# A change to a kernel

A Trainium2 kernel in raw Bass. Each change is traced through the code before it is run; then its result is given, and at the end why.

## The inputs

From the reference program:

~~~python
D_MODEL = 1024
BATCH = 1
SEQ = 256
DEPTH = 2
PLE_DIM = 256
N_MIXERS = 2
N_EVEN = (DEPTH + 1) // 2
N_ODD = DEPTH // 2
DH = 64
N_HEADS = D_MODEL // (2 * DH)
QK_WIDTH = N_HEADS * 2 * DH
V_WIDTH = N_HEADS * 2 * DH
QKV_WIDTH = 2 * QK_WIDTH + V_WIDTH
ATTN_SCALE = 1.0 / math.sqrt(DH)
ROPE_THETA = 10000.0
Q_BLOCK = 128
POOL_WINDOWS = (2, 4, 8, 16)
N_GROUPS = len(POOL_WINDOWS)
GROUP_W = D_MODEL // N_GROUPS
D_FF = 2816
N_EXPERTS = 8
TOP_K = 2
D_FF_EXPERT = 3584
RMS_EPS = 1e-6
kernel_name = "hybrid_diffattn_pool_moe_ple"
_drawn_inputs = setup_inputs
def setup_inputs(seed: int = 0) -> dict:
    key = jax.random.key(seed)
    ks = iter(jax.random.split(key, 40))
    f32 = jnp.float32
    def w(shape, fan_in):
        return jax.random.normal(next(ks), shape, f32) * (fan_in ** -0.5)
    def gain(shape):
        return 1.0 + 0.02 * jax.random.normal(next(ks), shape, f32)
    return {
        "x": jax.random.normal(next(ks), (BATCH, SEQ, D_MODEL), f32),
        "p": jax.random.normal(next(ks), (DEPTH, BATCH, SEQ, PLE_DIM), f32),
        "norm_mix": gain((DEPTH, D_MODEL)),
        "norm_ffn": gain((DEPTH, D_MODEL)),
        "norm_ple": gain((DEPTH, D_MODEL)),
        "attn_w_qkv": w((N_EVEN, D_MODEL, QKV_WIDTH), D_MODEL),
        "attn_w_o": w((N_EVEN, V_WIDTH, D_MODEL), V_WIDTH),
        "attn_q_norm": gain((N_EVEN, DH)),
        "attn_k_norm": gain((N_EVEN, DH)),
        "attn_lambda_q1": 0.1 * jax.random.normal(next(ks), (N_EVEN, DH), f32),
        "attn_lambda_k1": 0.1 * jax.random.normal(next(ks), (N_EVEN, DH), f32),
        "attn_lambda_q2": 0.1 * jax.random.normal(next(ks), (N_EVEN, DH), f32),
        "attn_lambda_k2": 0.1 * jax.random.normal(next(ks), (N_EVEN, DH), f32),
        "attn_subln": gain((N_EVEN, 2 * DH)),
        "pool_w": w((N_ODD, N_GROUPS, GROUP_W, GROUP_W), GROUP_W),
        "pool_b": 0.02 * jax.random.normal(next(ks), (N_ODD, N_GROUPS, GROUP_W), f32),
        "pool_scale": 1.0 + 0.1 * jax.random.normal(next(ks), (N_ODD, D_MODEL), f32),
        "ffn_w_gate": w((N_EVEN, D_MODEL, D_FF), D_MODEL),
        "ffn_w_up": w((N_EVEN, D_MODEL, D_FF), D_MODEL),
        "ffn_w_down": w((N_EVEN, D_FF, D_MODEL), D_FF),
        "moe_router": w((N_ODD, D_MODEL, N_EXPERTS), D_MODEL),
        "moe_w_gate": w((N_ODD, N_EXPERTS, D_MODEL, D_FF_EXPERT), D_MODEL),
        "moe_w_up": w((N_ODD, N_EXPERTS, D_MODEL, D_FF_EXPERT), D_MODEL),
        "moe_w_down": w((N_ODD, N_EXPERTS, D_FF_EXPERT, D_MODEL), D_FF_EXPERT),
        "ple_w_proj": w((DEPTH, PLE_DIM, D_MODEL), PLE_DIM),
        "ple_w_gate": w((DEPTH, D_MODEL, D_MODEL), D_MODEL),
    }
def setup_inputs(seed=0):
    import zlib
    import numpy as np
    out = dict(_drawn_inputs(seed))
    spreads = {}
    factors = {'norm_ple': 200.0,
     'attn_q_norm': 2.793,
     'attn_lambda_q1': 2.957,
     'attn_lambda_k1': 6.682,
     'attn_subln': 3.013,
     'pool_b': 19.354,
     'norm_ffn': 3.566,
     'attn_lambda_k2': 3.128,
     'pool_scale': 3.483}
    for name, (base, spread) in spreads.items():
        noise = np.random.default_rng([zlib.crc32(name.encode()), seed]).standard_normal(out[name].shape)
        drawn = base * np.exp(spread * noise) if base else spread * noise
        out[name] = __import__('jax').numpy.asarray(drawn.astype(out[name].dtype))
    for name, factor in factors.items():
        out[name] = (out[name] * factor).astype(out[name].dtype)
    return out
~~~

## The kernel

This version passes the check below. Parts that the changes do not touch are left out, as marked.

~~~python
from contextlib import ExitStack
import concourse.bass as bass
from concourse import mybir
F32 = mybir.dt.float32
BF16 = mybir.dt.bfloat16
F32R = mybir.dt.float32r
I32 = mybir.dt.int32
U32 = mybir.dt.uint32
ALU = mybir.AluOpType
ACT = mybir.ActivationFunctionType
AX_X = mybir.AxisListType.X
P = 128
SEQ = 256
TT = SEQ // P
D = 1024
KD = D // P
DH = 64
HEADS = D // (2 * DH)
SUB = 2 * HEADS
NE = 8
FF = 2816
FE = 3584
PLE = 256
EPS = 1e-6
LAM_INIT = 0.2
SCALE = DH ** -0.5
MASKED = -1e30
UNIT = 2048
RAW = 7
SPLIT = 3
AHEAD = 2
U_QKV = 0
U_WO = 12
SHARED = range(2, 16)
U_FFN = 16
JF = FF // 256
U_PLE0 = U_FFN + 3 * JF
U_POOL = U_PLE0 + 5
U_MOE = U_POOL + 1
FB = FE // 512
PER_EXPERT = 6 * FB
U_TURN = U_MOE + PER_EXPERT - 2
U_WIDE = U_MOE + 9
EXTRA = 3
SLOTS = P
def trunk(nc, dram):
    ctx = ExitStack()
    with ctx:
        def sb(name, shape, dt=F32):
            return ctx.enter_context(nc.sbuf_tensor(name, shape, dt))
        def sem(name):
            return ctx.enter_context(nc.semaphore(name))
        raw = sb("raw", [P, RAW, UNIT])
        w_hi = sb("w_hi", [P, SPLIT, UNIT], F32R)
        w_lo = sb("w_lo", [P, SPLIT, UNIT], F32R)
        resid = sb("resid", [P, TT, D])
        xs = sb("xs", [P, TT, D])
        a_hi = sb("a_hi", [P, UNIT], F32R)
        a_lo = sb("a_lo", [P, UNIT], F32R)
        wide = sb("wide", [P, 6144])
        h_t_hi = sb("h_t_hi", [P, 512], F32R)
        h_t_lo = sb("h_t_lo", [P, 512], F32R)
        xe_hi = sb("xe_hi", [P, D], F32R)
        xe_lo = sb("xe_lo", [P, D], F32R)
        y_hi = sb("y_hi", [P, D], F32R)
        y_lo = sb("y_lo", [P, D], F32R)
        tmp = sb("tmp", [P, UNIT])
        p_t_hi = sb("p_t_hi", [P, 2, 512], F32R)
        p_t_lo = sb("p_t_lo", [P, 2, 512], F32R)
        ident = sb("ident", [P, P])
        ones = sb("ones", [P, P])
        ones16 = sb("ones16", [P, P], BF16)
        before = sb("before", [P, P], BF16)
        causal = sb("causal", [P, P])
        iota_slot = sb("iota_slot", [P, SLOTS])
        iota_expert = sb("iota_expert", [P, NE])
        rope = sb("rope", [P, TT, 2, DH // 2])
        qk_gain = sb("qk_gain", [P, 2, DH])
        rope_g = sb("rope_g", [P, 2, TT, 4, DH // 2])
        lam_sum = sb("lam_sum", [P, 2])
        neg_lam = sb("neg_lam", [P, 1])
        sub_gain = sb("sub_gain", [P, 1])
        minus_half = sb("minus_half", [P, 16])
        mean_sq = sb("mean_sq", [P, 96])
        rstd = sb("rstd", [P, 96])
        smax = sb("smax", [P, 3, 4])
        esum = sb("esum", [P, 3, 4])
        inv_count = sb("inv_count", [P, 16])
        router = sb("router", [P, KD * NE])
        router_hi = sb("router_hi", [P, KD * NE + P - NE], F32R)
# ... lines 91 to 104 left out
        ps = ctx.enter_context(nc.psum_tensor("ps", [P, 8, 512], F32))
# ... lines 106 to 124 left out
        sig = [tmp[:, 1024:1536], tmp[:, 1536:2048]]
        landed = [sem(f"landed{i}") for i in range(RAW)]
        extra_landed = [sem(f"extra_landed{i}") for i in range(EXTRA)]
        (hi_ready, lo_ready, shared_ready, unit_used,
         x_landed, p_landed, gain_landed0, gain_landed1, small_landed, scale_landed, bias_landed, consts_ready,
         dve_chain, pool_chain, tile0_used, counts_inverted, bands_ready, mixer_scaled,
         p_transposed, p_hi_ready, p_lo_ready,
         squares_ready, mean_ready, rstd_ready, xs_ready, xs_transposed, xt_hi_ready, xt_lo_ready,
         resid_ready, block_copied,
         rope_g_ready, qk_squares, qk_mean, qk_rstd, qk_normed, qk_half, qk_rotated, qk_transposed, qk_t_copied,
# ... lines 135 to 138 left out
         silu_ready, hidden_ready, hidden_transposed, ht_hi_ready, ht_lo_ready, sig_ready, projected,
         pooled, pool_hi, pool_lo,
         router_hi_ready, router_lo_ready, routed, logits_t_ready, logits_ready, gap_ready, gap_exp, mask_ready, counted, more_ready,
         rows_hi, rows_lo, rows_lo0,
# ... lines 143 to 147 left out
         p_transposed p_hi_ready p_lo_ready
         squares_ready mean_ready rstd_ready xs_ready xs_transposed xt_hi_ready xt_lo_ready
         resid_ready block_copied
         rope_g_ready qk_squares qk_mean qk_rstd qk_normed qk_half qk_rotated qk_transposed qk_t_copied
# ... lines 152 to 155 left out
         silu_ready hidden_ready hidden_transposed ht_hi_ready ht_lo_ready sig_ready projected
         pooled pool_hi pool_lo
         router_hi_ready router_lo_ready routed logits_t_ready logits_ready gap_ready gap_exp mask_ready counted more_ready
         rows_hi rows_lo rows_lo0
         pick_ready gathered xe_hi_ready xe_lo_ready pick_transposed pick_t_copied
         y_hi_ready y_lo_ready scattered added stored""".split())
        gain_landed = [gain_landed0, gain_landed1]
        def in_wide(u):
            return U_WIDE <= u < U_WIDE + EXTRA
        def ring(u):
            return u if u < U_WIDE else u - EXTRA
        def raw_slot(u):
            if in_wide(u):
                at = (2 * D, 4 * D, 0)[u - U_WIDE]
                return wide[:, at:at + UNIT]
            return raw[:, ring(u) % RAW, :]
        def load_wait(eng, u, k=0):
            if in_wide(u):
                eng.wait_ge(extra_landed[u - U_WIDE], 16)
            else:
                eng.wait_ge(landed[ring(u) % RAW], 16 * (ring(u) // RAW + 1) + 16 * (PER_EXPERT // RAW) * k)
        def split_hi(u, k=0):
            load_wait(nc.scalar, u, k)
            if u == U_POOL:
                nc.scalar.wait_ge(mixer_scaled, 2)
            if u >= SPLIT:
                nc.scalar.wait_ge(unit_used, u - SPLIT + 1 + PER_EXPERT * k)
            nc.scalar.activation(w_hi[:, u % SPLIT, :], raw_slot(u), ACT.Copy).then_inc(hi_ready, 1)
        def split_lo(u, k=0):
            nc.vector.wait_ge(hi_ready, u + 1 + PER_EXPERT * k)
            n = UNIT // 2 if u in SHARED else UNIT
            nc.vector.tensor_tensor(w_lo[:, u % SPLIT, 0:n], raw_slot(u)[:, 0:n], w_hi[:, u % SPLIT, 0:n].bitcast(F32),
                                    ALU.subtract).then_inc(lo_ready, 1)
        def share_lo(u):
            nc.gpsimd.wait_ge(hi_ready, u + 1)
            n = UNIT // 2
            nc.gpsimd.tensor_tensor(w_lo[:, u % SPLIT, n:], raw_slot(u)[:, n:], w_hi[:, u % SPLIT, n:].bitcast(F32),
                                    ALU.subtract).then_inc(shared_ready, 1)
        def split_wait(eng, u, k=0):
            eng.wait_ge(lo_ready, u + 1 + PER_EXPERT * k)
            if u in SHARED:
                eng.wait_ge(shared_ready, u - SHARED[0] + 1)
        def load(eng, u, view, k=0):
            dst = raw_slot(u).rearrange("p (c n) -> p c n", c=view.shape[1])
            if in_wide(u):
                if u < U_WIDE + 2:
                    eng.wait_ge(pooled, 1)
                else:
                    eng.wait_ge(xs_ready, 20)
                eng.dma_start(dst, view).then_inc(extra_landed[u - U_WIDE], 16)
                return
            if u >= RAW:
                before_it = ring(u) - RAW
                split_wait(eng, before_it if before_it < U_WIDE else before_it + EXTRA, k)
            eng.dma_start(dst, view).then_inc(landed[ring(u) % RAW], 16)
        def product(out, x, w, first, last):
            nc.tensor.matmul(out, x[0], w[0], start=first, stop=False)
            nc.tensor.matmul(out, x[0], w[1], start=False, stop=False)
            return nc.tensor.matmul(out, x[1], w[0], start=False, stop=last)
        def weights(u, c, n0, n, width):
            at = c * width + n0
            return w_hi[:, u % SPLIT, at:at + n], w_lo[:, u % SPLIT, at:at + n]
        def acts(c, tt):
            at = c * SEQ + tt * P
            return a_hi[:, at:at + P], a_lo[:, at:at + P]
        block = ctx.enter_context(nc.Block())
        @block.sync
        def _(sp):
            def chunks(w, c0, c, n0, n):
                return w.rearrange("(c p) n -> p c n", p=P)[:, c0:c0 + c, n0:n0 + n]
            sp.dma_start(resid[:, :, :], dram["x"][0].rearrange("(t p) d -> p t d", p=P)).then_inc(x_landed, 16)
            sp.dma_start(gain_bc[0], dram["norm_mix"][0].partition_broadcast(P)).then_inc(gain_landed0, 16)
            u = U_QKV
            for nb in range(6):
                for half in range(2):
                    load(sp, u, chunks(dram["attn_w_qkv"][0], 4 * half, 4, 512 * nb, 512))
                    u += 1
            def load_gain(n):
                if n >= 3:
                    sp.wait_ge(xs_ready, 4 * (n - 1))
                name = ("norm_mix", "norm_ffn", "norm_ple")[n % 3]
                sp.dma_start(gain_bc[n % 2], dram[name][n // 3].partition_broadcast(P)).then_inc(gain_landed[n % 2], 16)
            for nb in range(2):
                for half in range(2):
                    load(sp, u, chunks(dram["attn_w_o"][0], 4 * half, 4, 512 * nb, 512))
                    u += 1
            wg, wu, wd = (dram[n][0] for n in ("ffn_w_gate", "ffn_w_up", "ffn_w_down"))
            for j in range(JF):
                if j == 2:
                    sp.wait_ge(o_transposed, 4)
                    load_gain(1)
                    load_gain(2)
                    sp.dma_start(scale_bc, dram["pool_scale"][0].partition_broadcast(P)).then_inc(scale_landed, 16)
                    sp.dma_start(bias_row, dram["pool_b"][0].rearrange("g e -> (g e)").unsqueeze(0)).then_inc(bias_landed, 16)
                if j == 5:
                    load_gain(3)
                for w in (wg, wu):
                    load(sp, u, chunks(w, 0, KD, 256 * j, 256))
                    u += 1
                if j:
                    load(sp, u, chunks(wd, 2 * (j - 1), 2, 0, D))
                    u += 1
            load(sp, u, chunks(wd, 2 * (JF - 1), 2, 0, D))
            u += 1
            def load_ple(layer, u, k=0):
                load(sp, u, chunks(dram["ple_w_proj"][layer], 0, 2, 0, D), k)
                for n in range(4):
                    load(sp, u + 1 + n, chunks(dram["ple_w_gate"][layer], 4 * (n % 2), 4, 512 * (n // 2), 512), k)
            load_ple(0, u)
            load(sp, U_POOL, dram["pool_w"][0].rearrange("g (c p) e -> p (g c) e", p=P))
            ge, ue, de = (dram[n][0] for n in ("moe_w_gate", "moe_w_up", "moe_w_down"))
            def expert_rows(w, e, c0, c, n0, n):
                m = w.rearrange("e (c p) n -> e p c n", p=P)[bass.ds(e, 1), :, c0:c0 + c, n0:n0 + n]
                return m.rearrange("a p c n -> (a p) c n")
            def load_expert(e, e_before, u, k, first=False):
                for f in range(FB):
                    if first and f == 1:
                        load_gain(4)
                    if first and f == 4:
                        split_wait(sp, U_WIDE + 2)
                        load_gain(5)
                    for w in (ge, ue):
                        for half in range(2):
                            load(sp, u, expert_rows(w, e, 4 * half, 4, 512 * f, 512), k)
                            u += 1
                    if f or not first:
                        for half in range(2):
                            load(sp, u, expert_rows(de, e if f else e_before, 4 * ((f - 1) % FB) + 2 * half, 2, 0, D), k)
                            u += 1
            load_expert(0, None, U_MOE, 0, first=True)
            with sp.Fori(1, NE) as it:
                load_expert(it, it - 1, U_TURN, it - 1)
            sp.wait_ge(more_ready, 1)
            extra = sp.value_load(more[0:1, 0:1], min_val=0, max_val=NE)
            with sp.If(extra > 0):
                load_expert(0, NE - 1, U_TURN, NE - 1)
                with sp.Fori(1, NE) as it:
                    load_expert(it, it - 1, U_TURN, it + (NE - 1))
            turns = extra + (NE - 1)
            for half in range(2):
                load(sp, U_TURN + half, expert_rows(de, NE - 1, 4 * (FB - 1) + 2 * half, 2, 0, D), turns)
            load_ple(1, U_TURN + 2, turns)
            out = dram["out"][0].rearrange("(t p) d -> p t d", p=P)
            for n in range(4):
                half, tt = n // 2, n % 2
                sp.wait_ge(resid_ready, 4 * 4 + n + 1)
                cols = slice(512 * half, 512 * half + 512)
                sp.dma_start(out[:, tt, cols], resid[:, tt, cols]).then_inc(stored, 16)
            sp.wait_ge(stored, 64)
        def dense_group(j):
            return U_FFN if j == 0 else U_FFN - 1 + 3 * j
        def dense_down(j):
            return U_PLE0 - 1 if j == JF - 1 else dense_group(j + 1) + 2
        def turn_unit(t0, f):
            return U_TURN + PER_EXPERT * (t0 - 1) + 6 * f + (2 if t0 == 0 and f == 0 else 0)
        XT_OF = {0: 0, 1: 1, 2: 2, 4: 3, 5: 4}
        NORM_BANKS = {n: (3, 4, 5, 6) if n == 5 else (4, 5, 6, 7) for n in XT_OF}
        PROJ_BANKS = ((0, 1, 2, 3), (0, 1, 2, 7))
        GATE_BANKS = ((4, 5, 6, 7), (3, 4, 5, 6))
        MEANS_AT = (3, 4, 7, 8)
        ROTATE_AT = (4, 5, 8, 9)
        WO_BANKS = ((1, 4), (2, 5))
        BUFS = 3
        RESID_TILE = {1: (3, 4), 2: (2, 4), 3: (3, 4), 4: (2, 4)}
        xs_flat = xs[:, :, :].rearrange("p t n -> p (t n)")
        def quarter(a, tt, b):
            return a[:, :].rearrange("p (c s) -> p c s", c=KD)[:, 4 * b:4 * b + 4, tt * P:(tt + 1) * P]
        def bank4(bank):
            return ps[:, bank, :].rearrange("p (c s) -> p c s", c=4)
        def pool_half(y, a, g):
            return (y if g < 2 else a)[:, 512 * (g % 2):512 * (g % 2) + 512]
        HEAD_TILES = TT * HEADS
        def keys_of(i):
            return P * (i // HEADS + 1)
        @block.tensor
        def _(pe):
            def unit(u, k=0):
                split_wait(pe, u, k)
            def transpose_norm(n):
                k = XT_OF[n]
                for q in range(4):
                    tt, b = q // 2, q % 2
                    pe.wait_ge(xs_ready, 4 * n + q + 1)
                    for c in range(4):
                        last = nc.tensor.transpose(ps[:, NORM_BANKS[n][q], c * P:(c + 1) * P],
                                                   xs[:, tt, (4 * b + c) * P:(4 * b + c + 1) * P], ident[:, :])
                    last.then_inc(xs_transposed, 1)
            def tile512(u, half, bank, tt):
                for c in range(4):
                    last = product(ps[:, bank, :], acts(4 * half + c, tt), weights(u, c, 0, 512, 512),
                                   half == 0 and c == 0, half == 1 and c == 3)
                return last
            def block512(u, half, banks, k=0, norm=None, early=False):
                unit(u, k)
                for tt in range(TT):
                    if norm is not None:
                        pe.wait_ge(xt_lo_ready, 4 * XT_OF[norm] + 2 * tt + half + 1)
                    last = tile512(u, half, banks[tt], tt)
                    if early and tt == 0:
                        last.then_inc(tile0_used, 1)
                last.then_inc(unit_used, 1)
            def project(layer, tt, u):
                for half in range(2):
                    for c in range(2):
                        at = c * SEQ + tt * P
                        last = product(ps[:, PROJ_BANKS[layer][2 * tt + half], :],
                                       (p_t_hi[:, layer, at:at + P], p_t_lo[:, layer, at:at + P]),
                                       weights(u, c, 512 * half, 512, D), c == 0, c == 1)
                return last
            def gates(layer, u, k=0):
                for n in range(4):
                    half = n // 2
                    block512(u + n, n % 2, GATE_BANKS[layer][2 * half:2 * half + 2], k,
                             norm=3 * layer + 2 if n < 2 else None, early=n == 3)
            def transpose_qk(s):
                pe.wait_ge(qk_rotated, 2 * (s + 1))
                pe.wait_ge(block_copied, 8)
                for pair in range(4):
                    if s == 1:
                        pe.wait_ge(qk_t_copied, pair + 1)
                    for h in (2 * pair, 2 * pair + 1):
                        for tt in range(TT):
                            at = (h % 2) * SEQ + tt * P
                            last = nc.tensor.transpose(ps[:, 4 + pair, at:at + P],
                                                       qkv[:, tt, s * D + h * P:s * D + (h + 1) * P], ident[:, :])
                    last.then_inc(qk_transposed, 1)
            pe.wait_ge(consts_ready, 1)
            transpose_norm(0)
            for nb in range(6):
# ... lines 385 to 390 left out
                for half in range(2):
                    block512(U_QKV + 2 * nb + half, half, (2 * (nb % 4), 2 * (nb % 4) + 1), norm=0 if nb == 0 else None)
                if nb == 1:
                    pe.wait_ge(xt_lo_ready, 4)
# ... lines 395 to 404 left out
            def score(i, c):
                qt, h, nk = i // HEADS, i % HEADS, keys_of(i)
                at, rows = 256 * c, slice(DH * c, DH * c + DH)
                nc.tensor.matmul(ps[:, i % BUFS, at:at + nk], q_t[rows, h, qt * P:(qt + 1) * P],
                                 qkv[rows, 0:qt + 1, h * P:(h + 1) * P], start=True, stop=False)
                return nc.tensor.matmul(ps[:, i % BUFS, at + nk - P:at + nk], ident[:, :], causal[:, :],
                                        start=False, stop=True)
            pe.wait_ge(block_copied, 12)
            for i in range(HEAD_TILES + 8):
# ... lines 414 to 464 left out
            for n in range(3):
                tile512(U_WO + n, n % 2, WO_BANKS[n // 2][1], 1).then_inc(unit_used, 1)
            block512(U_WO + 3, 1, WO_BANKS[1], early=True)
            def transpose_hidden(g, k=0):
                pe.wait_ge(hidden_ready, g + 1 + FB * k)
                if g:
                    pe.wait_ge(ht_lo_ready, g + FB * k)
                for n in range(4):
                    src = (n % 2) * 256 + (n // 2) * P if g < JF else n * P
                    last = nc.tensor.transpose(ps[:, 2, n * P:(n + 1) * P], hidden[:, src:src + P], ident[:, :])
                last.then_inc(hidden_transposed, 1)
# ... lines 476 to 516 left out
            for q in range(4):
                cols = slice(512 * (q % 2), 512 * (q % 2) + 512)
                nc.tensor.matmul(ps[:, q, :], ones[0:1, :], bias_row[:, cols], start=True, stop=False)
            pe.wait_ge(bands_ready, 1)
            for g in range(4):
# ... lines 522 to 524 left out
                for c in (2 * g, 2 * g + 1):
                    at = SEQ * (c % 2)
                    first, own = slice(c * P, (c + 1) * P), slice(D + c * P, D + (c + 1) * P)
                    nc.tensor.matmul(ps[:, 4 + g, at:at + SEQ], a_hi[:, first], band_hi[:, g, :], start=True, stop=False)
                    nc.tensor.matmul(ps[:, 4 + g, at:at + SEQ], a_lo[:, first], band_hi[:, g, :], start=False, stop=False)
                    nc.tensor.matmul(ps[:, 4 + g, at:at + 16], a_hi[:, first], band_lo[:, g, :], start=False, stop=False)
                    nc.tensor.matmul(ps[:, 4 + g, at:at + SEQ], a_hi[:, own], band_own[:, g, :], start=False, stop=False)
                    last = nc.tensor.matmul(ps[:, 4 + g, at:at + SEQ], a_lo[:, own], band_own[:, g, :],
                                            start=False, stop=True)
                last.then_inc(pooled, 1)
            unit(U_POOL)
            for tt in range(TT):
                for g in range(4):
                    if tt == 0:
                        pe.wait_ge(pool_lo, g + 1)
                    at = 256 * (g % 2)
                    x = (y_hi, y_lo) if g < 2 else (a_hi, a_lo)
                    for c in range(2):
                        xc = slice((2 * (g % 2) + c) * SEQ + tt * P, (2 * (g % 2) + c) * SEQ + (tt + 1) * P)
                        last = product(ps[:, 2 * tt + g // 2, at:at + 256], (x[0][:, xc], x[1][:, xc]),
                                       weights(U_POOL, 2 * g + c, 0, 256, 256), False, g % 2 == 1 and c == 1)
                if tt == 0:
                    last.then_inc(tile0_used, 1)
# ... lines 548 to 550 left out
            for b in range(2):
                for tt in range(TT):
                    pe.wait_ge(xt_lo_ready, 4 * XT_OF[4] + 2 * tt + b + 1)
                for c in range(4 * b, 4 * b + 4):
                    x = a_hi[:, c * SEQ:(c + 1) * SEQ], a_lo[:, c * SEQ:(c + 1) * SEQ]
                    r = slice(NE * c, NE * c + P)
                    nc.tensor.matmul(ps[:, 0, 0:SEQ], router_hi[:, r], x[0], start=c == 0, stop=False)
                    nc.tensor.matmul(ps[:, 0, 0:SEQ], router_hi[:, r], x[1], start=False, stop=False)
                    last = nc.tensor.matmul(ps[:, 0, 0:SEQ], router_lo[:, r], x[0], start=False, stop=c == KD - 1)
            last.then_inc(routed, 1)
            pe.wait_ge(logits_t_ready, 1)
# ... lines 562 to 565 left out
            pe.wait_ge(mask_ready, 1)
            nc.tensor.matmul(ps[:, 1, 0:8], before[:, :], mask[:, 0, :], start=True, stop=True)
            nc.tensor.matmul(ps[:, 1, 8:16], before[:, :], mask[:, 1, :], start=True, stop=False)
            nc.tensor.matmul(ps[:, 1, 8:16], ones16[:, :], mask[:, 0, :], start=False, stop=True)
            nc.tensor.matmul(ps[:, 1, 16:24], ones16[:, :], mask[:, 2, :], start=True, stop=True).then_inc(counted, 1)
            def gather(t0, k=0):
                pe.wait_ge(pick_ready, t0 + 1 + k)
                if t0 >= 2:
                    pe.wait_ge(added, 4 * (t0 - 1 + k))
                for c in range(KD):
                    for tt in range(TT):
                        last = nc.tensor.matmul(ps[:, 5 + c // 4, (c % 4) * P:(c % 4 + 1) * P],
                                                xs[:, tt, c * P:(c + 1) * P],
                                                pick[:, tt * SLOTS:(tt + 1) * SLOTS], start=tt == 0, stop=tt == TT - 1)
                    if c % 4 == 3:
                        last.then_inc(gathered, 1)
            def scatter(q, t, k=0):
                pe.wait_ge(y_lo_ready, t + 1 + k)
                pe.wait_ge(pick_t_copied, t + 1 + k)
                if q < 2:
                    pe.wait_ge(xe_lo_ready, 2 * (t + 2 + k))
                else:
                    pe.wait_ge(added, 4 * (t + k) + q - 1)
                tt, half = q // 2, q % 2
                for y, stop in ((y_hi, False), (y_lo, True)):
                    last = nc.tensor.matmul(ps[:, 5 + q % 2, :], pick_t[:, tt * P:(tt + 1) * P],
                                            y[:, 512 * half:512 * half + 512], start=not stop, stop=stop)
                last.then_inc(scattered, 1)
            def down(u, f, half, g, k=0):
                unit(u, k)
                pe.wait_ge(ht_lo_ready, g + 1 + FB * k)
                for n in range(2):
                    for c in range(2):
                        at = (2 * half + c) * P
                        last = product(ps[:, 3 + n, :], (h_t_hi[:, at:at + P], h_t_lo[:, at:at + P]),
                                       weights(u, c, 512 * n, 512, D), f == 0 and half == 0 and c == 0,
                                       f == FB - 1 and half == 1 and c == 1)
                last.then_inc(unit_used, 1)
            def turn(t0, k=0):
                for f in range(FB):
                    u, g = turn_unit(t0, f), JF + FB * t0 + f
                    for n, freed in ((0, silu_ready), (1, hidden_ready)):
                        for half in range(2):
# ... lines 609 to 611 left out
                            if half == 0:
                                pe.wait_ge(freed, g + FB * k)
                            for c in range(4):
                                at = (4 * half + c) * P
# ... lines 616 to 622 left out
                    if f == 2:
# ... lines 624 to 628 left out
                        last.then_inc(pick_transposed, 1)
                    if f == FB - 1:
                        gather(t0 + 1, k)
                    if f or t0:
                        if f == 1 and t0:
                            pe.wait_ge(y_lo_ready, t0 + k)
                        for half in range(2):
                            down(u, (f - 1) % FB, half, g - 1, k)
                            u += 1
                    if f == 1 and t0:
# ... lines 639 to 645 left out
            turns = extra + (NE - 1)
            with pe.Fori(1, turns + 1) as it:
                turn(1, it - 1)
            for half in range(2):
                down(U_TURN + half, FB - 1, half, JF + FB - 1, turns)
            unit(U_TURN + 2, turns)
            pe.wait_ge(pick_t_copied, turns + 1)
            project(1, 0, U_TURN + 2)
            for q in range(4):
                scatter(q, 0, turns)
            project(1, 1, U_TURN + 2).then_inc(unit_used, 1)
            transpose_norm(5)
            gates(1, U_TURN + 3, turns)
        @block.scalar
        def _(act):
            def used(u, k=0):
                act.wait_ge(unit_used, u + 1 + PER_EXPERT * k)
            def square_norm(n, tiles=range(TT)):
                for tt in tiles:
                    if 1 <= n <= 4:
                        act.wait_ge(resid_ready, 4 * (n - 1) + RESID_TILE[n][tt])
                    nc.scalar.activation(xs[:, tt, :], resid[:, tt, :], ACT.Square,
                                         accum_out=mean_sq[:, tt:tt + 1]).then_inc(squares_ready, 1)
            def transposed_hi(n):
                for q in range(4):
                    tt, b = q // 2, q % 2
                    act.wait_ge(xs_transposed, 4 * XT_OF[n] + q + 1)
                    nc.scalar.activation(quarter(a_hi, tt, b), bank4(NORM_BANKS[n][q]), ACT.Copy).then_inc(xt_hi_ready, 1)
            def sigmoids(layer, n, u, k=0):
                for tt in range(TT):
                    q = 2 * n + tt
                    if n == 1 and tt == 0:
                        act.wait_ge(tile0_used, 3 if layer == 0 else 5)
                    else:
                        used(u, k)
                    if q >= 2:
                        act.wait_ge(resid_ready, 8 * (layer + 1) + q - 1)
                    if layer == 0 and q == 0:
                        act.wait_ge(bands_ready, 1)
                    nc.scalar.activation(sig[tt], ps[:, GATE_BANKS[layer][q], :], ACT.Sigmoid).then_inc(sig_ready, 1)
# ... lines 686 to 690 left out
            for u in range(U_QKV, U_WO):
                if u not in (4, 8):
                    split_hi(u + AHEAD)
                if u % 2 == 0:
# ... lines 695 to 719 left out
                if nb >= 4:
                    s = nb - 4
                    for pair in range(4):
                        act.wait_ge(qk_transposed, 4 * s + pair + 1)
                        if s == 0:
                            dst = q_t[:, 2 * pair:2 * pair + 2, :].rearrange("p h (t s) -> p h t s", t=TT)
                        else:
                            dst = qkv[:, :, 2 * pair * P:(2 * pair + 2) * P].rearrange("p t (h s) -> p h t s", h=2)
                        src = ps[:, 4 + pair, :].rearrange("p (h t s) -> p h t s", h=2, t=TT)
# ... lines 729 to 767 left out
            def silus(g, u, k=0):
                used(u, k)
                if g:
                    act.wait_ge(hidden_ready, g + FB * k)
                nc.scalar.activation(silu, ps[:, 0, :], ACT.Silu).then_inc(silu_ready, 1)
            def hidden_hi(g, k=0):
                act.wait_ge(hidden_transposed, g + 1 + FB * k)
                nc.scalar.activation(h_t_hi[:, :], ps[:, 2, :], ACT.Copy).then_inc(ht_hi_ready, 1)
            square_norm(1)
# ... lines 777 to 794 left out
            for q in range(4):
                act.wait_ge(xs_ready, 4 * 3 + q + 1)
                nc.scalar.activation(a_hi[:, 512 * q:512 * q + 512], xs_flat[:, 512 * q:512 * q + 512],
                                     ACT.Copy).then_inc(rows_hi, 1)
            for g in range(4):
                act.wait_ge(pooled, g + 1 if g < 2 else 4)
                nc.scalar.activation(pool_half(y_hi, a_hi, g), ps[:, 4 + g, :], ACT.Copy).then_inc(pool_hi, 1)
            split_hi(U_POOL + AHEAD)
            square_norm(4)
            transposed_hi(4)
            split_hi(U_MOE + AHEAD)
            act.wait_ge(routed, 1)
            nc.scalar.activation(logits_t, ps[0:NE, 0, 0:SEQ], ACT.Copy).then_inc(logits_t_ready, 1)
            act.wait_ge(gap_ready, 1)
            nc.scalar.activation(top_w[:, :, 1:2], top_w[:, :, 0:1], ACT.Exp).then_inc(gap_exp, 1)
            def tokens_hi(t, k=0):
                for b in range(2):
                    act.wait_ge(gathered, 2 * (t + k) + b + 1)
                    nc.scalar.activation(xe_hi[:, 512 * b:512 * b + 512], ps[:, 5 + b, :],
                                         ACT.Copy).then_inc(xe_hi_ready, 1)
            def result_hi(u, k=0):
                used(u, k)
                nc.scalar.activation(y_hi[:, :].rearrange("p (b n) -> p b n", b=2), ps[:, 3:5, :],
                                     ACT.Copy).then_inc(y_hi_ready, 1)
            def turn(t0, k=0):
                for f in range(FB):
                    u, g = turn_unit(t0, f), JF + FB * t0 + f
                    if f or t0:
                        split_hi(u + AHEAD, k)
# ... lines 824 to 826 left out
                    split_hi(u + 3 + AHEAD, k)
                    if f == FB - 1:
                        tokens_hi(t0 + 1, k)
                    if f or t0:
# ... lines 831 to 839 left out
            turns = extra + (NE - 1)
            with act.Fori(1, turns + 1) as it:
                turn(1, it - 1)
            split_hi(U_TURN + AHEAD, turns)
            split_hi(U_TURN + 1 + AHEAD, turns)
            result_hi(U_TURN + 1, turns)
            split_hi(U_TURN + 2 + AHEAD, turns)
            for tt in range(TT):
                act.wait_ge(added, 4 * turns + 2 * tt + 2)
                square_norm(5, (tt,))
            transposed_hi(5)
            for n in range(2):
                if n == 0:
                    split_hi(U_TURN + 3 + AHEAD, turns)
                    split_hi(U_TURN + 4 + AHEAD, turns)
                sigmoids(1, n, U_TURN + 4 + 2 * n, turns)
        @block.vector
        def _(dve):
            chain = [0]
            def then(ins):
                chain[0] += 1
                ins.then_inc(dve_chain, 1)
                dve.wait_ge(dve_chain, chain[0])
            def used(u, k=0):
                dve.wait_ge(unit_used, u + 1 + PER_EXPERT * k)
            def norm_rows(n):
# ... lines 866 to 869 left out
                for q in range(4):
# ... lines 871 to 874 left out
                    nc.vector.scalar_tensor_tensor(out=xs[:, tt, cols], in0=resid[:, tt, cols], scalar=rstd[:, tt:tt + 1],
                                                   in1=gain_bc[n % 2][:, cols], op0=ALU.mult,
                                                   op1=ALU.mult).then_inc(xs_ready, 1)
            def transposed_lo(n):
                for q in range(4):
                    tt, b = q // 2, q % 2
                    dve.wait_ge(xt_hi_ready, 4 * XT_OF[n] + q + 1)
                    nc.vector.tensor_tensor(quarter(a_lo, tt, b), bank4(NORM_BANKS[n][q]),
                                            quarter(a_hi, tt, b).bitcast(F32), ALU.subtract).then_inc(xt_lo_ready, 1)
            def mean_of(at, n, width):
                return nc.vector.tensor_scalar(mean_sq[:, at:at + n], mean_sq[:, at:at + n], 1.0 / width, EPS,
                                               ALU.mult, ALU.add)
            dve.wait_ge(x_landed, 16)
# ... lines 888 to 891 left out
            def small_inputs():
# ... lines 893 to 896 left out
                for s in range(2):
                    for n, (angle, half) in enumerate(((0, 0), (1, 1), (0, 1), (1, 0))):
                        gain = qk_gain[:, s, half * 32:half * 32 + 32].unsqueeze(1).to_broadcast([P, TT, 32])
                        last = nc.vector.tensor_tensor(rope_g[:, s, :, n, :], rope[:, :, angle, :], gain, ALU.mult)
                last.then_inc(rope_g_ready, 1)
                dve.wait_ge(consts_ready, 1)
                nc.vector.reciprocal(inv_count[:, :], inv_count[:, :]).then_inc(counts_inverted, 1)
                nc.vector.tensor_scalar(sub_gain[:, :], sub_gain[:, :], 1.0 - LAM_INIT, None, ALU.mult)
            def embeddings_lo():
                for layer in range(2):
                    dve.wait_ge(p_hi_ready, layer + 1)
                    nc.vector.tensor_tensor(p_t_lo[:, layer, :], ps[:, 6 + layer, :], p_t_hi[:, layer, :].bitcast(F32),
                                            ALU.subtract).then_inc(p_lo_ready, 1)
            def router_and_lambda():
                dve.wait_ge(router_hi_ready, 1)
                nc.vector.tensor_tensor(router_lo[:, 0:KD * NE], router[:, :], router_hi[:, 0:KD * NE].bitcast(F32),
                                        ALU.subtract).then_inc(router_lo_ready, 1)
                dve.wait_ge(lam_exp, 1)
                then(nc.vector.tensor_tensor(neg_lam[:, :], lam_sum[:, 1:2], lam_sum[:, 0:1], ALU.subtract))
                then(nc.vector.tensor_scalar(neg_lam[:, :], neg_lam[:, :], LAM_INIT, None, ALU.subtract))
            def qk_mean_squares(m):
                at = 16 + SUB * m
                dve.wait_ge(qk_squares, m + 1)
                then(nc.vector.tensor_reduce(mean_sq[:, at:at + SUB], squares.rearrange("p (g d) -> p g d", g=SUB),
                                             AX_X, ALU.add))
                mean_of(at, SUB, DH).then_inc(qk_mean, 1)
            def rotate(m):
# ... lines 924 to 926 left out
                def factor(n):
                    return rope_g[:, s, tt, n, :].unsqueeze(1).to_broadcast([P, SUB, 32])
                at = 16 + SUB * m
                dve.wait_ge(qk_rstd, m + 1)
# ... lines 931 to 953 left out
            def softmax_end(j):
                b, nk = j % BUFS, keys_of(j)
                dve.wait_ge(exp_ready, 2 * (j + 1))
                then(nc.vector.reciprocal(esum[:, b, 2:4], esum[:, b, 0:2]))
                then(nc.vector.tensor_tensor(esum[:, b, 3:4], esum[:, b, 3:4], neg_lam[:, :], ALU.mult))
                second = probs[:, b, 256:256 + nk]
                then(nc.vector.tensor_scalar(second, second, esum[:, b, 3:4], None, ALU.mult))
                nc.vector.scalar_tensor_tensor(out=probs[:, b, 0:nk], in0=probs[:, b, 0:nk], scalar=esum[:, b, 2:3],
                                               in1=second, op0=ALU.mult, op1=ALU.add).then_inc(probs_ready, 1)
            for i in range(HEAD_TILES + 9):
                if i < HEAD_TILES:
                    b, nk = i % BUFS, keys_of(i)
                    dve.wait_ge(scores_ready, i + 1)
                    then(nc.vector.tensor_reduce(smax[:, b, 0:2],
                                                 ps[:, b, :].rearrange("p (c n) -> p c n", c=2)[:, :, 0:nk],
                                                 AX_X, ALU.max))
                    nc.vector.tensor_scalar(smax[:, b, 2:4], smax[:, b, 0:2], -SCALE, None,
                                            ALU.mult).then_inc(shift_ready, 1)
                if 1 <= i < HEAD_TILES + 1:
# ... lines 973 to 992 left out
            for u in range(U_WO + 1, U_FFN):
                split_lo(u + AHEAD)
                if u % 2:
                    nb = (u - U_WO) // 2
                    for tt in range(TT):
                        if nb == 1 and tt == 0:
                            dve.wait_ge(tile0_used, 1)
                        else:
                            used(u)
                        r = resid[:, tt, 512 * nb:512 * nb + 512]
                        nc.vector.tensor_tensor(r, r, ps[:, WO_BANKS[nb][tt], :], ALU.add).then_inc(resid_ready, 1)
            def hiddens(g, u, k=0):
                used(u, k)
                dve.wait_ge(silu_ready, g + 1 + FB * k)
                if g:
                    dve.wait_ge(hidden_transposed, g + FB * k)
                nc.vector.tensor_tensor(hidden, silu, ps[:, 1, :], ALU.mult).then_inc(hidden_ready, 1)
            def hidden_lo(g, k=0):
                dve.wait_ge(ht_hi_ready, g + 1 + FB * k)
                nc.vector.tensor_tensor(h_t_lo[:, :], ps[:, 2, :], h_t_hi[:, :].bitcast(F32),
                                        ALU.subtract).then_inc(ht_lo_ready, 1)
# ... lines 1014 to 1024 left out
            for tt in range(TT):
                if tt == 0:
                    dve.wait_ge(tile0_used, 2)
                else:
                    used(dense_down(JF - 1))
                for half in range(2):
                    r = resid[:, tt, 512 * half:512 * half + 512]
                    nc.vector.tensor_tensor(r, r, ps[:, 4 + 2 * tt + half, :], ALU.add).then_inc(resid_ready, 1)
            def add_gated(layer, n):
                for tt in range(TT):
                    q = 2 * n + tt
                    dve.wait_ge(sig_ready, 4 * layer + q + 1)
                    nc.vector.tensor_tensor(sig[tt], sig[tt], ps[:, PROJ_BANKS[layer][2 * tt + n], :],
                                            ALU.mult).then_inc(projected, 1)
                    dve.wait_ge(projected, 4 * layer + q + 1)
                    r = resid[:, tt, 512 * n:512 * n + 512]
                    nc.vector.tensor_tensor(r, r, sig[tt], ALU.add).then_inc(resid_ready, 1)
# ... lines 1042 to 1059 left out
            for q in range(4):
                tt, half = q // 2, slice(512 * (q % 2), 512 * (q % 2) + 512)
                if tt == 0:
                    dve.wait_ge(tile0_used, 4)
                else:
                    used(U_POOL)
                nc.vector.tensor_tensor(resid[:, tt, half], resid[:, tt, half], ps[:, q, :],
                                        ALU.add).then_inc(resid_ready, 1)
            norm_rows(4)
            transposed_lo(4)
            split_lo(U_MOE + AHEAD)
            dve.wait_ge(logits_ready, 1)
            then(nc.vector.tensor_copy(logits[:, :, :].rearrange("p t e -> p (t e)"), ps[:, 2, 0:TT * NE]))
# ... lines 1073 to 1078 left out
            for tt in range(TT):
                for n in range(2):
                    last = nc.vector.tensor_scalar(chose[:, tt, n, :], iota_expert[:, :], top_f[:, tt, n:n + 1], None,
                                                   ALU.is_equal)
            then(last)
# ... lines 1084 to 1087 left out
            then(nc.vector.scalar_tensor_tensor(out=place[:, :, 0:NE],
                                                in0=ps[:, 1, 0:TT * NE].rearrange("p (t e) -> p t e", t=TT), scalar=1.0,
                                                in1=mask[:, 0:TT, :], op0=ALU.add, op1=ALU.mult))
            then(nc.vector.tensor_scalar(place[:, :, 0:NE], place[:, :, 0:NE], 1.0, None, ALU.subtract))
            then(nc.vector.tensor_scalar(place[:, :, NE:2 * NE], place[:, :, 0:NE], float(SLOTS), None, ALU.subtract))
            then(nc.vector.tensor_reduce(tokens[:, 0:1], ps[:, 1, 2 * NE:3 * NE], AX_X, ALU.max))
            nc.vector.tensor_scalar(more[:, :], tokens[:, 0:1], float(SLOTS), float(NE), ALU.is_gt,
                                    ALU.mult).then_inc(more_ready, 1)
            def picks(t, k=0):
                if t:
                    dve.wait_ge(pick_transposed, t + k)
                for tt in range(TT):
                    last = nc.vector.tensor_scalar(pick[:, tt * SLOTS:(tt + 1) * SLOTS], iota_slot[:, :],
                                                   place[:, tt, bass.ds(t + k, 1)], None, ALU.is_equal)
                last.then_inc(pick_ready, 1)
            def tokens_lo(t, k=0):
                for b in range(2):
                    dve.wait_ge(xe_hi_ready, 2 * (t + k) + b + 1)
                    cols = slice(512 * b, 512 * b + 512)
                    nc.vector.tensor_tensor(xe_lo[:, cols], ps[:, 5 + b, :], xe_hi[:, cols].bitcast(F32),
                                            ALU.subtract).then_inc(xe_lo_ready, 1)
            def result_lo(t, k=0):
                dve.wait_ge(y_hi_ready, t + 1 + k)
                nc.vector.tensor_tensor(y_lo[:, :].rearrange("p (b n) -> p b n", b=2), ps[:, 3:5, :],
                                        y_hi[:, :].bitcast(F32).rearrange("p (b n) -> p b n", b=2),
                                        ALU.subtract).then_inc(y_lo_ready, 1)
            def add_result(q, t, k=0):
                tt, half = q // 2, q % 2
                dve.wait_ge(scattered, 4 * (t + k) + q + 1)
                r = resid[:, tt, 512 * half:512 * half + 512]
                nc.vector.scalar_tensor_tensor(out=r, in0=ps[:, 5 + q % 2, :], scalar=gate[:, tt, bass.ds(t + k, 1)],
                                               in1=r, op0=ALU.mult, op1=ALU.add).then_inc(added, 1)
            picks(0)
            dve.wait_ge(gap_exp, 1)
            then(nc.vector.tensor_scalar(top_w[:, :, 2:3], top_w[:, :, 1:2], 1.0, None, ALU.add))
            then(nc.vector.reciprocal(top_w[:, :, 2:3], top_w[:, :, 2:3]))
            then(nc.vector.tensor_tensor(top_w[:, :, 3:4], top_w[:, :, 1:2], top_w[:, :, 2:3], ALU.mult))
            for tt in range(TT):
                for at in (0, NE):
                    last = nc.vector.tensor_scalar(gate[:, tt, at:at + NE], chose[:, tt, 0, :], top_w[:, tt, 2:3], None,
                                                   ALU.mult)
            then(last)
# ... lines 1130 to 1136 left out
            def turn(t0, k=0):
                for f in range(FB):
                    u, g = turn_unit(t0, f), JF + FB * t0 + f
                    for n in range(0 if f or t0 else 1, 4):
                        split_lo(u + n + AHEAD, k)
                    hiddens(g, u + 3, k)
# ... lines 1143 to 1148 left out
                    if f == 3:
                        picks(t0 + 1, k)
                    if f == FB - 1:
                        tokens_lo(t0 + 1, k)
                    if f or t0:
# ... lines 1154 to 1180 left out
        def _(pool):
            chain = [0]
            def then(ins):
                chain[0] += 1
                ins.then_inc(pool_chain, 1)
                pool.wait_ge(pool_chain, chain[0])
# ... lines 1187 to 1201 left out
            nc.gpsimd.iota(iota_expert[:, :], pattern=[[1, NE]], base=0, channel_multiplier=0,
                           allow_small_or_imprecise_dtypes=True).then_inc(consts_ready, 1)
            pool.wait_ge(consts_ready, 1)
            def root(at, n):
                return nc.gpsimd.tensor_tensor(rstd[:, at:at + n], mean_sq[:, at:at + n], minus_half[:, 0:n], ALU.pow)
            def norm_root(n):
                for tt in range(TT):
                    pool.wait_ge(mean_ready, 2 * n + tt + 1)
                    root(tt, 1).then_inc(rstd_ready, 1)
# ... lines 1211 to 1217 left out
            pool.dma_start(sub_gain[:, :], dram["attn_subln"].rearrange("a p -> p a"),
                           allow_slow_non_contiguous=True).then_inc(small_landed, 16)
            norm_root(0)
            for layer in range(2):
# ... lines 1222 to 1224 left out
            def rotate_half(m):
                s, tt = m // 2, m % 2
                pool.wait_ge(qk_normed, m + 1)
                if m == 0:
                    pool.wait_ge(rope_g_ready, 1)
                else:
                    pool.wait_ge(qk_rotated, m)
                x1 = qkv[:, tt, s * D:(s + 1) * D].rearrange("p (g d) -> p g d", g=SUB)[:, :, 0:32]
                nc.gpsimd.tensor_tensor(turned[1].rearrange("p (g d) -> p g d", g=SUB), x1,
                                        rope_g[:, s, tt, 3, :].unsqueeze(1).to_broadcast([P, SUB, 32]),
                                        ALU.mult).then_inc(qk_half, 1)
# ... lines 1236 to 1291 left out
_INS = ["x", "p", "norm_mix", "norm_ffn", "norm_ple", "attn_w_qkv", "attn_w_o", "attn_q_norm", "attn_k_norm",
# ... lines 1293 to 1295 left out
def kernel(**inputs):
# ... lines 1297 to 1306 left out
    for key, a in arrays.items():
        dram[key[3:-5]] = nc.dram_tensor(key, a.shape, mybir.dt.from_np(a.dtype), kind="ExternalInput").ap()
    dram["out"] = nc.dram_tensor("out_0_dram", (1, SEQ, D), F32, kind="ExternalOutput").ap()
# ... lines 1310 to 1313 left out
~~~

## The check

Each version is built for the chip and then run in the instruction-level simulator with its race detector on. The run must end, and the outputs must be finite and agree with the reference within bounds. A version can fail by a data race, a semaphore race, a deadlock, NaN or inf, wrong values, a read of memory that it has not written, or a refusal by the build. The simulator fills memory that was never written with NaN and refuses most reads of bytes that still belong to an earlier tile.

## Change 1, to the kernel above

~~~diff
--- before.py
+++ after.py
@@ -40,8 +40,8 @@
 FB = FE // 512
 PER_EXPERT = 6 * FB
 U_TURN = U_MOE + PER_EXPERT - 2
-U_WIDE = U_MOE + 9
 EXTRA = 3
+U_WIDE = U_TURN - RAW - EXTRA
 SLOTS = P
 def trunk(nc, dram):
     ctx = ExitStack()
@@ -198,10 +198,6 @@
         def load(eng, u, view, k=0):
             dst = raw_slot(u).rearrange("p (c n) -> p c n", c=view.shape[1])
             if in_wide(u):
-                if u < U_WIDE + 2:
-                    eng.wait_ge(pooled, 1)
-                else:
-                    eng.wait_ge(xs_ready, 20)
                 eng.dma_start(dst, view).then_inc(extra_landed[u - U_WIDE], 16)
                 return
             if u >= RAW:
@@ -267,31 +263,43 @@
             def expert_rows(w, e, c0, c, n0, n):
                 m = w.rearrange("e (c p) n -> e p c n", p=P)[bass.ds(e, 1), :, c0:c0 + c, n0:n0 + n]
                 return m.rearrange("a p c n -> (a p) c n")
-            def load_expert(e, e_before, u, k, first=False):
+            def expert_units(e, e_before, u, first=False):
+                units = []
                 for f in range(FB):
-                    if first and f == 1:
-                        load_gain(4)
-                    if first and f == 4:
-                        split_wait(sp, U_WIDE + 2)
-                        load_gain(5)
-                    for w in (ge, ue):
-                        for half in range(2):
-                            load(sp, u, expert_rows(w, e, 4 * half, 4, 512 * f, 512), k)
-                            u += 1
+                    views = [expert_rows(w, e, 4 * half, 4, 512 * f, 512) for w in (ge, ue) for half in range(2)]
                     if f or not first:
-                        for half in range(2):
-                            load(sp, u, expert_rows(de, e if f else e_before, 4 * ((f - 1) % FB) + 2 * half, 2, 0, D), k)
-                            u += 1
-            load_expert(0, None, U_MOE, 0, first=True)
+                        views += [expert_rows(de, e if f else e_before, 4 * ((f - 1) % FB) + 2 * half, 2, 0, D)
+                                  for half in range(2)]
+                    units += [(u + n, view) for n, view in enumerate(views)]
+                    u += len(views)
+                return units
+            def load_expert(e, e_before, k):
+                for u, view in expert_units(e, e_before, U_TURN):
+                    load(sp, u, view, k)
+            first_expert = expert_units(0, None, U_MOE, first=True)
+            extras = [item for item in first_expert if in_wide(item[0])]
+            for u, view in first_expert:
+                if u == U_MOE + RAW - 3:
+                    load_gain(4)
+                if u == U_MOE + RAW + 1:
+                    sp.wait_ge(pooled, 1)
+                    load(sp, *extras[0])
+                    load(sp, *extras[1])
+                if u == U_MOE + RAW + 2:
+                    sp.wait_ge(xs_ready, 20)
+                    load(sp, *extras[2])
+                if not in_wide(u):
+                    load(sp, u, view)
             with sp.Fori(1, NE) as it:
-                load_expert(it, it - 1, U_TURN, it - 1)
+                load_expert(it, it - 1, it - 1)
             sp.wait_ge(more_ready, 1)
             extra = sp.value_load(more[0:1, 0:1], min_val=0, max_val=NE)
             with sp.If(extra > 0):
-                load_expert(0, NE - 1, U_TURN, NE - 1)
+                load_expert(0, NE - 1, NE - 1)
                 with sp.Fori(1, NE) as it:
-                    load_expert(it, it - 1, U_TURN, it + (NE - 1))
+                    load_expert(it, it - 1, it + (NE - 1))
             turns = extra + (NE - 1)
+            load_gain(5)
             for half in range(2):
                 load(sp, U_TURN + half, expert_rows(de, NE - 1, 4 * (FB - 1) + 2 * half, 2, 0, D), turns)
             load_ple(1, U_TURN + 2, turns)
~~~

### Trace

1. The diff, in order.
   - Constants: `U_WIDE` goes from `U_MOE + 9` to `U_TURN - RAW - EXTRA`, and `EXTRA` now comes first.
   - `load`: the waits on `pooled` and `xs_ready` leave the `in_wide` branch.
   - `expert_units` builds (unit, view) lists, and `load_expert` issues one list.
   - The first expert is issued by a loop that places `load_gain(4)`, the three `extras` (semaphores `extra_landed`, buffer `wide`) and both waits.
   - `load_gain(5)` moves from f = 4 of the first expert to after all turns, and its `split_wait(sp, U_WIDE + 2)` goes.

2. Numbers. `JF` = 11, `U_PLE0` = 49, `U_POOL` = 54, `U_MOE` = 55, `FB` = 7, `PER_EXPERT` = 42, `U_TURN` = 95. `U_WIDE` was 64 and becomes 85. The wide units are 85, 86, 87, at `wide[:, 2048:4096]`, `wide[:, 4096:6144]` and `wide[:, 0:2048]`, each 2048 elements. `EXTRA` and `RAW` are both defined before use.

3. Unit numbering. f = 0 of the first expert has four units, 55 to 58. Later f have six: f = 1 is 59–64, f = 5 is 83–88, f = 6 is 89–94. The list has 4 + 36 = 40 units and ends at 94, just before `U_TURN`. Units 85 and 86 are the two `ue` halves (c = 4, n = 512) and 87 is the first `de` half (c = 2, n = 1024). `load` takes c from `view.shape[1]`, so 4·512 and 2·1024 both fill 2048. The comprehension keeps the consumers' order: ge, ge, ue, ue, de, de.

4. Does the shorter ring still match counts and slots? Units up to 84 have `ring(u) = u`; 88 gives 85, 94 gives 91, 95 gives 92. The skipped units use `extra_landed`, so loads into `raw` have consecutive ring numbers. Unit 88 lands in slot 85 % 7 = 1 and waits there for 16·13, the thirteenth load of slot 1 (ring 1, 8, …, 85). A turn adds 42/7 = 6 loads per slot, matching `16 * (PER_EXPERT // RAW) * k`. This closes.

5. Slot reuse. Unit 64 waits for split 57. Unit 88 has `before_it` = 78, unit 94 has 84; both are below 85 and unshifted. Unit 95 has `before_it` = 85, becoming 88. Inside a turn, unit 95 + n waits for 88 + n + 42k, the prior occupant: a middle k = 3 asks `lo_ready` ≥ 88 + 1 + 126 = 215. No turn unit is inside 85–87, so a turn never revisits `extra_landed`. The tail, units 95–101 with k = `turns`, uses the same formula.

6. Could the new SP order deadlock? Gain 4 is issued at u = 59, as before, after `xs_ready` ≥ 12. Before unit 63 SP waits `pooled` ≥ 1; pooling consumes nothing loaded after 62. Before unit 64 it waits `xs_ready` ≥ 20, the end of `norm_rows(4)`, which needs gain 4 (already issued) and the mixer result of unit 54. Vector calls `norm_rows(4)` before `split_lo(57)`, so that norm needs no split 57. Unit 63 needs split 56: ACT issues `split_hi(U_POOL + AHEAD)` after its pool copies, needing only pooling and earlier loads. Nothing waits back on SP's later loads.

7. The early wide loads. The old unit 64 followed the load of 63, whose wait on split 56 implied `lo_ready` ≥ 57. ACT reaches `split_hi(56)` only after `act.wait_ge(pooled, g + 1 if g < 2 else 4)` with g = 3, so the old destinations were overwritten after all four pool groups. Units 85 and 86 now go before unit 63, behind only split 55 (from unit 62) and `pooled` ≥ 1. Is anything in `wide[:, 2048:6144]` still read then?
   - If `bias_row` is there: its matmuls precede the first pool group on PE, and the Trainium skill's TensorE page states that matmuls start and complete in program order, so `pooled` ≥ 1 covers those reads.
   - If `scale_bc` is there: `split_hi(U_POOL)` waits `mixer_scaled` ≥ 2, and split 55 comes after it in `hi_ready` order, so SP's wait covers it.
   - If the bands were there, groups 1 to 3 would still read them after `pooled` ≥ 1. The aliases are set in lines left out. The explicit threshold of 1 fits the bias row, but the printed lines do not prove where the bands are. This stays an unproved risk, not a found fault.

8. Unit 87, over `wide[:, 0:2048]`, comes after the load of unit 63 and `xs_ready` ≥ 20. That is after split 56 and after norm 4 has read gain 4, the same protection that the old unit 66 had. This closes.

9. The extras stay unread longer, until about unit 87's split instead of 66's. What else writes there meanwhile? The old `split_wait(sp, U_WIDE + 2)` before `load_gain(5)` suggests that `gain_bc[1]` overlaps an extra. The new call follows seven mandatory trips of the first Fori. Already at k = 0, unit 95 makes SP wait split 88, `lo_ready` ≥ 89. Vector issues `split_lo` in order and each waits on its `hi_ready`, so the ACT and Vector reads of 85–87 are over. No other printed write to `wide` in that span appears; the omitted parts of `turn` cannot be judged.

10. Gain 5 itself. Its own `xs_ready` ≥ 16 covers norm 3's reads of `gain_bc[1]`. It remains the third increment of `gain_landed1`, to 48. Norm 5 runs after every turn, and SP issues this load before the tail units, without depending on norm 5. No cycle forms.

11. First readers of the extras: `load_wait` asks `extra_landed[i]` ≥ 16, one DMA each. The Trainium skill's DMA page says that only the full 16 shows all data landed, and each unit has its own semaphore. The loop skips 85–87 through `if not in_wide(u)`, so each is loaded once. In dynamic trips the views keep the same `bass.ds` indices and only get built before the loads in the same body.

12. Forecast: ring arithmetic, semaphore counts and SP order all close. The riskiest new access is the DMA of units 85 and 86 into `wide` ahead of split 56; `sp.wait_ge(pooled, 1)` closes it for the bias row and split 55 for the scale row. A race there would need the bands in that range. A pass is the likelier outcome.

Verdict before the run: it passes the check (chance of passing: 80 in 100).

### Result

The version passed the check.

## Why change 1 passed

A near version failed with a data race:

~~~text
RaceCondition: Single-core race (core 0)
WRITE(raw) without proper synchronization with prior op READ(raw) which is DVE instruction #454, but this WRITE is only synchronized with DVE instructions through #453. The current op is SDMA packets on HWDGE queue of SP (qSPDynamicHW) engines 0,1,2,3,4,5,6,7,8,9,10,11,12,13,14,15 (#145 on engine 0).
Prior Instruction I-7240 : DVE TensorTensor wait:S[hi_ready]>=R[DVE_tmp_7237] out=[dt.float32r@w_lo_set+2048:[[6144, 128], [1, 2048]]] in=[dt.float32@raw_set+2048:[[14336, 128], [1, 2048]], dt.float32@w_hi_set+2048:[[6144, 128], [1, 2048]]] op=AluOpType.subtract  update:S[lo_ready]++1
[cut]
~~~

From that version to this one:

~~~diff
--- before.py
+++ after.py
@@ -42,5 +42,5 @@
 U_TURN = U_MOE + PER_EXPERT - 2
 EXTRA = 3
-U_WIDE = U_TURN - EXTRA
+U_WIDE = U_TURN - RAW - EXTRA
 SLOTS = P
 def trunk(nc, dram):
~~~

The easiest break is slot reuse across turns. `load` picks the earlier occupant with `before_it if before_it < U_WIDE else before_it + EXTRA` and adds 42 per trip. A slot's previous unit is 10 numbers back once the wide units lie between them, but 7 back when none do. A static unit reused with different k needs one answer for every k.

With `U_WIDE = U_TURN - RAW - EXTRA` = 85, unit 95 has ring 92 and `before_it` 85, so it waits on split 88 + 42k: `lo_ready` 89 at k = 0, 131 at k = 1. Both are right.

In the near version `U_WIDE` was 92. Units 95 to 101 then had `before_it` 85 to 91, below 92 and unshifted. That is right at k = 0 but three splits short from k = 1: unit 95 waited for 128, while slot 1 was last read by split 130. The message fits: `raw_set+2048` is slot 1, `w_hi_set+2048` is 130 % 3 = 1. Unit 136's wait for 130 covers split 129, likely DVE #453, and split 130 is likely #454; the message does not name units.

The rule, from the code: `U_WIDE` must be at most `U_TURN - RAW - EXTRA`. This version sits on that bound.

On a chip. No chip run of this version is shown, and a pass in the simulator leaves that open.

The trace in hindsight. The forecast was right. Step 5 decided it, with step 4's ring counts: "unit 95 + n waits for 88 + n + 42k" holds at every k, and its 215 at k = 3 recounts. Step 12 ranks the early DMA of units 85 and 86 as riskiest, while the near version broke on the `U_WIDE` bound that step 5 checked.

Step 7 left the place of the bands open, and steps 7 and 9 guess at aliases in left-out lines. The pass shows no race there in the simulator, but it does not show where the bands lie.

To carry over. When side-buffer units are moved inside a ring whose waits are reused over loop trips, recompute the previous occupant of each of the first RAW looped units at k = 0 and at k = 1, since a wait right on the first trip can fall short on the next.
